# A change to a kernel

A Trainium2 kernel in raw Bass for eight cores. Each change is traced through the code before it is run; then its result is given, and at the end why.

## The inputs

From the reference program:

~~~python
D_MODEL = 1024
BATCH = 8
SEQ = 2048
DEPTH = 1
EPS = 1e-6
MLA_HEADS = 8
MLA_NOPE = 64
MLA_ROPE = 32
MLA_VDIM = 64
MLA_Q_RANK = 384
MLA_KV_RANK = 256
MLA_QK = MLA_NOPE + MLA_ROPE
MLA_WIDTH = MLA_HEADS * MLA_VDIM
ROPE_THETA = 10000.0
Q_BLOCK = 128
GLA_HEADS = 4
GLA_DK = D_MODEL // 2
GLA_DV = D_MODEL
GLA_HK = GLA_DK // GLA_HEADS
GLA_HV = GLA_DV // GLA_HEADS
GLA_GATE_RANK = 16
GLA_GATE_NORM = 16.0
GLA_CHUNK = 64
SPLITS = (MLA_Q_RANK, MLA_KV_RANK, MLA_ROPE, MLA_WIDTH,
          GLA_DK, GLA_DK, GLA_DV, GLA_GATE_RANK, GLA_DV,
          D_MODEL, D_MODEL)
D_IN = sum(SPLITS)
def setup_inputs(seed: int = 0) -> dict:
    key = jax.random.key(seed)
    ks = jax.random.split(key, 20)
    def w(k, shape, fan_in):
        return jax.random.normal(k, shape, jnp.float32) * fan_in ** -0.5
    def gain(k, shape):
        return 1.0 + 0.02 * jax.random.normal(k, shape, jnp.float32)
    x = jax.random.normal(ks[0], (BATCH, SEQ, D_MODEL), jnp.float32)
    positions = (jnp.arange(SEQ, dtype=jnp.int32)[None, :]
                 + jax.random.randint(ks[1], (BATCH, 1), 0, 64, dtype=jnp.int32))
    return {
        'x': x,
        'positions': positions,
        'g_in': gain(ks[2], (DEPTH, D_MODEL)),
        'w_in': w(ks[3], (DEPTH, D_MODEL, D_IN), D_MODEL),
        'g_q': gain(ks[4], (DEPTH, MLA_Q_RANK)),
        'w_uq': w(ks[5], (DEPTH, MLA_Q_RANK, MLA_HEADS * MLA_QK), MLA_Q_RANK),
        'g_kv': gain(ks[6], (DEPTH, MLA_KV_RANK)),
        'w_ukv': w(ks[7], (DEPTH, MLA_KV_RANK, MLA_HEADS * (MLA_NOPE + MLA_VDIM)), MLA_KV_RANK),
        'w_gla_gate': w(ks[8], (DEPTH, GLA_GATE_RANK, GLA_DK), GLA_GATE_RANK),
        'b_gla_gate': 0.01 * jax.random.normal(ks[9], (DEPTH, GLA_DK), jnp.float32),
        'g_gla': gain(ks[10], (DEPTH, GLA_HV)),
        'w_proj_mla': w(ks[11], (DEPTH, MLA_WIDTH, D_MODEL), MLA_WIDTH),
        'w_proj_gla': w(ks[12], (DEPTH, GLA_DV, D_MODEL), GLA_DV),
        'w_out': w(ks[13], (DEPTH, D_MODEL, D_MODEL), D_MODEL),
        'g_final': gain(ks[14], (D_MODEL,)),
    }
~~~

## The kernel

This version passes the check below. Parts that the changes do not touch are left out, as marked.

~~~python
import math
import numpy as np
import concourse.bass as bass
import concourse.mybir as mybir
from concourse.bass_utils import run_bass_kernel_spmd
F32 = mybir.dt.float32
BF16 = mybir.dt.bfloat16
I32 = mybir.dt.int32
AF = mybir.ActivationFunctionType
ALU = mybir.AluOpType
DSZ = {F32: 4, BF16: 2, I32: 4}
S = 2048
D = 1024
NT = 16
NC4 = 4
EPS = 1e-6
DIN = 6320
C_CQ, C_CKV, C_KR, C_ZM, C_QG, C_KG, C_VG, C_ALR, C_ZG, C_GM, C_GG = (
    0, 384, 640, 672, 1184, 1696, 2208, 3232, 3248, 4272, 5296)
NXB = 4
NPT = 3
UNITS = 40
SCALE = 96.0 ** -0.5
TWO_PI = 2 * math.pi
C1 = 6.28125
C2 = TWO_PI - C1
class Arena:
    def __init__(self, nc, nbytes):
        self.t = nc.alloc_sbuf_tensor("arena", [128, nbytes // 4], F32)
        self.nbytes = nbytes
        self.top = 0
        self.views = {F32: self.t}
    def at(self, off, dtype, n):
        sz = DSZ[dtype]
        assert off % 4 == 0 and off + n * sz <= self.nbytes, ("SBUF arena overflow", off, n * sz, self.nbytes)
        if dtype not in self.views:
            self.views[dtype] = self.t.bitcast(dtype)
        return self.views[dtype][:, off // sz: off // sz + n]
    def tile(self, dtype, n, align=64):
        off = (self.top + align - 1) // align * align
        self.top = off + n * DSZ[dtype]
        return self.at(off, dtype, n)
class Banks:
    def __init__(self, nc):
        self.full = [nc.alloc_semaphore(f"bank{b}_full") for b in range(8)]
        self.drained = [nc.alloc_semaphore(f"bank{b}_drained") for b in range(8)]
        self.n_full = [0] * 8
        self.n_drained = [0] * 8
        self.of = {}
    def take(self, key, b, drains=1, fills=1):
        before = self.n_drained[b]
        self.n_full[b] += fills
        self.n_drained[b] += drains
        self.of[key] = (b, self.n_full[b], before, self.n_drained[b])
class Engine:
    def __init__(self, e):
        self.e = e
        self.seen = {}
    def wait_ge(self, sem, value):
        if value > self.seen.get(sem.name, 0):
            self.seen[sem.name] = value
            self.e.wait_ge(sem, value)
BLOCKS = ("qg", "kg", "vg0", "vg1", "zg0", "zg1", "zm", "wpm", "gm0", "gm1", "pg0", "gg0", "pg1", "gg1", "wo0", "wo1")
def r3(ap, a):
    return ap.rearrange("p (a b) -> p a b", a=a)
def k3(dram2d):
    return dram2d.rearrange("(kc p) n -> p kc n", p=128)
PIECES = {"lat": 8, "sm": 8, "X1": 3, "X2": 3, "q": 3, "k": 2, "v": 4, "qg": 8, "kg": 8}
def group(key):
    n = PIECES[key[0]]
    return [("F", key, k) for k in range(n)]
def order_front():
    def lat(c, j, k0, k1):
        return group(("lat", c, j))[k0:k1]
    def tensor(s):
        c, i = s // 4 - 1, s % 4
        if c < 0:
            return {1: [("rtr", 0, 0), ("rtr", 0, 1)], 2: [("rtr", 1, 0), ("rtr", 1, 1), ("rtr", 2, 0), ("rtr", 2, 1)],
                    3: [("rtr", 3, 0), ("rtr", 3, 1)]}.get(s, [])
        if c > 3:
            return [("ones", 3, 3), ("ones", 3, 4)] + group(("v", 0, 1))
        if i == 0:
            return group(("sm", c)) + ([("ones", c - 1, 3), ("ones", c - 1, 4)] if c else []) + lat(c, 0, 0, 4)
        first = {9: ("q", 0, 0), 10: ("X1", 0), 11: ("X2", 0), 13: ("k", 0, 0), 14: ("v", 0, 0), 15: ("X1", 1),
                 17: ("q", 0, 1), 18: ("X2", 1), 19: ("k", 0, 1)}
        mine = group(first[s]) if s in first else []
        if i == 1:
            return lat(c, 0, 4, 8) + lat(c, 1, 0, 4) + mine + lat(c, 1, 4, 8)
        if i == 2:
            return lat(c, 2, 0, 6) + mine + [("ones", c, 0)] + lat(c, 2, 6, 8) + lat(c, 3, 0, 4) + [("ones", c, 1)]
        return lat(c, 3, 4, 8) + mine + [("ones", c, 2)] + lat(c, 4, 0, 8)
    def scalar(s):
        c, i = s // 4 - 1, s % 4
        out = {9: [("ev", ("q", 0, 0))], 15: [("ev", ("v", 0, 0))], 17: [("ev", ("q", 0, 1))], 20: [("ev", ("v", 0, 1))]}.get(s, [])
        if i == 0:
            return ([("sq", c - 1, 3), ("sq", c - 1, 4)] if c > 0 else []) + ([("norm", 3, 4)] if c > 3 else []) + out
        if i == 1:
            return ([("norm", c - 1, 4)] if c > 0 else []) + ([("sq", c, 0)] if c >= 0 else []) + out
        if c < 0:
            return out
        if i == 2:
            return [("alr", c), ("sq", c, 1)] + out
        return [("sq", c, 2)] + out + [("norm", c, 2)]
    def vector(s):
        c, i = s // 4 - 1, s % 4
        out = {10: [("ropeA", 0)], 11: [("ropeB", 0)], 12: [("ropeC", 0)], 14: [("ev", ("k", 0, 0))], 15: [("ropeA", 1)],
               18: [("ropeB", 1)], 19: [("ropeC", 1)], 20: [("ev", ("k", 0, 1))]}.get(s, [])
        if i == 0:
            return ([("nlat", c - 1, 2)] if c > 0 else []) + out + ([("nlat", 3, 4)] if c > 3 else [])
        if i == 1:
            return ([("kr", c)] if c >= 0 else []) + ([("nlat", c - 1, 4)] if c > 0 else []) + out
        if c < 0:
            return out
        return ([("krope", c)] if i == 2 else []) + out
    out = [("xs", 0), ("xn", 0), ("xs", 1), ("xn", 1), ("xt", 0), ("sin", 0), ("xs", 2)]
    for s in range(NT + 5):
# ... lines 117 to 125 left out
            act += scalar(s) + x3
        dve = vector(s)
        out += pe + act + dve[0:1] + x2 + dve[1:]
        if s < 4:
            out += [("rtc",) + g[1:] for g in pe if g[0] == "rtr"]
    return out
def attention_units():
    return [(p, c, hh, k) for p in range(4) for c in range(NC4) for hh in range(2) for k in range(2 * c + 2)]
N_QKG = (5, 7, 8, 12)
def order_attention():
    units = attention_units()
    qkg = [(w, l, c) for c in range(NC4) for l in range(4) for w in ("qg", "kg")]
    out = []
    fill, done, cost, total = [], 0, 0.0, 1.0
    def weight(u):
        p, c, hh, k = units[u]
        return 0.6 + 0.6 if k == 2 * c + 1 else 1.0
    ends = [v for v, (p, c, hh, k) in enumerate(units) if k == 2 * c + 1]
    for u in range(len(units) + 5):
        if u < len(units):
            if u % UNITS == 0:
                p = u // UNITS
                groups = []
                if p == 0:
                    for c in range(2, NC4):
                        groups += [("X1", c), ("X2", c), ("q", 0, c), ("k", 0, c), ("v", 0, c)]
                mine = [qkg.pop(0) for _ in range(N_QKG[p])]
                if p + 1 < 4:
                    for c in range(NC4):
                        groups += [("q", p + 1, c), mine.pop(0), ("k", p + 1, c), ("v", p + 1, c)]
                groups += mine
                out += fill[done:]
                fill, done, cost = [f for g in groups for f in group(g)], 0, 0.0
                total = sum(weight(v) for v in range(u, u + UNITS))
            out.append(("S", u))
        if u - 3 in ends:
            out.append(("rcp", ends.index(u - 3)))
        if 2 <= u < len(units) + 2:
            out.append(("PV", u - 2))
        if u - 4 in ends:
            out.append(("scale", ends.index(u - 4)))
        if u < len(units):
            cost += weight(u)
            until = min(len(fill), int(math.ceil(len(fill) * cost / total)))
            out += fill[done:until]
            done = until
    return out
def order_gates():
    chains = [(c, l) for c in range(NC4) for l in range(4)]
    out = []
    for i in range(2 * NT):
        out.append(("vg", i // 2, i % 2))
        if i % 2 == 0:
            j = i // 2
            out += [("gate",) + chains[j], ("gexp",) + chains[j], ("gln",) + chains[j], ("scan",) + chains[j]]
            if j > 0:
                out += [("gexps",) + chains[j - 1], ("gmul",) + chains[j - 1]]
    out += [("gexps",) + chains[-1], ("gmul",) + chains[-1]]
    return out
def order_gla():
    zg = [("zg", m, c) for c in range(NC4) for m in range(8)]
    zm = [("zm", m, c) for m in range(4) for c in range(NC4)]
    groups = zg + zm
    out = groups[:4] + [("kst", 0)]
    done = 4
    for i in range(2 * NT + 3):
        if done < len(groups):
            out.append(groups[done])
            done += 1
        if i + 1 < 2 * NT - 2:
            out.append(("kst", i + 1))
        if i < 2 * NT:
            out.append(("st0", i))
        if 0 <= i - 1 < 2 * NT:
            out.append(("st1", i - 1))
        if 0 <= i - 2 < 2 * NT:
            out.append(("st2a", i - 2))
        if 0 <= i - 3 < 2 * NT:
            out.append(("st2b", i - 3))
    return out + groups[done:]
def order_merge():
    return [(which, m, c) for which in ("ym", "yg") for m in range(8) for c in range(NC4)]
def build_program():
    nc = bass.Bass("TRN2", target_bir_lowering=False)
    def din(name, shape, dt=F32):
        return nc.dram_tensor(name, shape, dt, kind="ExternalInput").ap()
    x_d = din("x", [S, D])
    pos_d = din("pos", [128, NT], I32)
    gin_d = din("g_in", [1, D])
# ... lines 215 to 226 left out
    out_d = nc.dram_tensor("out", [S, D], F32, kind="ExternalOutput").ap()
    A = Arena(nc, 212736)
    psum = nc.alloc_psum_tensor("psum", [128, 4096], F32)
    psum_b = psum.bitcast(BF16)
    B = Banks(nc)
    def bank(i):
        return psum[:, i * 512:(i + 1) * 512]
    def bank2(i):
        return r3(psum[:, i * 512:(i + 2) * 512], 2)
    def bank_b(i):
        return psum_b[:, i * 1024:(i + 1) * 1024]
    hT = r3(A.tile(BF16, 8 * S), 8)
    slots = [A.tile(BF16, 4096) for _ in range(4)]
    off_oT = (A.top + 63) // 64 * 64
    oT = r3(A.tile(BF16, 4 * S), 4)
    junk = A.tile(BF16, D)
    ident_b = A.tile(BF16, 128)
    ident_f = A.tile(F32, 128)
    ones_b = A.tile(BF16, 128)
    maskb = A.tile(BF16, 128)
    mask01 = A.tile(BF16, 128)
    eps_t = A.tile(F32, 1)
    half_t = A.tile(F32, 1)
    mhalf = A.tile(F32, 2)
    lnq_t = A.tile(F32, 1)
    sign_t = A.tile(F32, 1)
    gq_t = A.tile(F32, 3)
    gkv_t = A.tile(F32, 2)
    ggl_t = A.tile(F32, 2)
    nbg_t = A.tile(F32, 4)
    dec = r3(A.tile(F32, 4 * NT), 4)
    posi = A.tile(I32, NT)
    posf = A.tile(F32, NT)
    freqrow = A.tile(F32, 16)
    st0 = A.tile(F32, 3 * NT)
    ss4 = [A.tile(F32, 6) for _ in range(2)]
# ... lines 263 to 265 left out
    o_cq, o_ckv, o_QR, o_wuq, o_wukv, o_qg, o_kg, o_end = 55296, 67584, 75776, 83968, 88576, 92672, 109056, 125440
    assert base + o_end <= A.nbytes, (base + o_end, A.nbytes)
    def at(off, dtype, n):
        return A.at(base + off, dtype, n)
    Qall = r3(at(o_Q, BF16, 4 * S), 4)
    alr = at(o_Q, F32, S)[96:128, :]
    wga = at(o_Q + 8192, F32, 512)[96:128, :]
    V = [r3(at(o_V + 6144 * i, BF16, NT * 192), NT) for i in range(2)]
    PT = [r3(at(o_PT + 2048 * i, BF16, 1024), 2) for i in range(NPT)]
# ... lines 275 to 278 left out
    QR = [at(o_QR + 4096 * i, BF16, S) for i in range(2)]
    wuq = r3(at(o_wuq, BF16, 3 * 768), 3)
    wukv = r3(at(o_wukv, BF16, 2 * 1024), 2)
    qgT = r3(at(o_qg, BF16, 4 * S), 4)
# ... lines 283 to 292 left out
    xs = [at(o_qg + 4096 * i, F32, D) for i in range(NXB)]
    xn = [at(o_kg + 2048 * i, BF16, D) for i in range(2)]
    gin_bc = at(o_kg + 4096, F32, D)
    ropet = [at(o_kg + 8192 + 2048 * i, F32, 512) for i in range(4)]
    gA = [at(o_K + 2048 * i, F32, 512) for i in range(2)]
    gB = [at(o_K + 4096 + 2048 * i, F32, 512) for i in range(2)]
    gC = [at(o_K + 8192 + 2048 * i, F32, 512) for i in range(2)]
# ... lines 300 to 319 left out
    UN = attention_units()
    FRONT, ATTN, GATES, GLA, MERGE = order_front(), order_attention(), order_gates(), order_gla(), order_merge()
    NU = len(UN)
    ENDS = [u for u, (p, c, hh, k) in enumerate(UN) if k == 2 * c + 1]
    def unit_n0(u):
        p, c, hh, k = UN[u]
        return 256 if k == 2 * c + 1 else 0
    def block_of(u):
        p, c, hh, k = UN[u]
        return (p * NC4 + c) * 2 + hh
    def block_ends(u):
        p, c, hh, k = UN[u]
        return k == 2 * c + 1
    n_misc = 0
    IN_FRONT = [st[1] for st in FRONT if st[0] == "F" and st[2] == 0]
    for st in FRONT + ATTN:
        if st[0] == "xt":
            B.take(st, 2)
        elif st[0] == "rtr":
            B.take(st, n_misc % 2)
            n_misc += 1
        elif st[0] == "ones" and st[2] in (0, 3):
            B.take(("norm",) + (st[1], (2, 4)[st[2] // 3]), 0)
        elif st[0] == "F" and st[2] == 0:
            if st[1][0] == "lat":
                B.take(st[1], 3 + st[1][2])
            elif st[1][0] == "sm":
                B.take(st[1], 1, drains=2)
            elif st[1] in IN_FRONT:
                B.take(st[1], 0 if st[1] in (("q", 0, 0), ("q", 0, 1), ("k", 0, 0)) else 1)
            else:
                B.take(st[1], n_misc % 2)
                n_misc += 1
# ... lines 353 to 358 left out
    for st in GATES:
# ... lines 360 to 365 left out
    for st in GLA:
        if st[0] in ("zg", "zm"):
# ... lines 368 to 379 left out
    for n, st in enumerate(MERGE):
# ... lines 381 to 383 left out
        for hf in range(2):
            B.take(("f", t, hf), 4 + hf + 2 * (t % 2))
    sem = nc.alloc_semaphore
    d_cq = [sem(f"d_cq{j}") for j in range(3)]
    d_ckv, d_sm = sem("d_ckv"), sem("d_sm")
    d_slot = [sem(f"d_slot{i}") for i in range(5)]
    d_wuq, d_wukv = sem("d_wuq"), sem("d_wukv")
    n_loads = [0] * 5
    W = {}
    def load(name, slot, after, kcn=8):
        n_loads[slot] += 1
        i = BLOCKS.index(name)
        W[name] = (slot, n_loads[slot], r3(slots[slot], kcn), slots[slot], wblk_d[i * 128:(i + 1) * 128, :], after)
# ... lines 397 to 413 left out
    g_const, v_const, g_vones, g_gcon = sem("g_const"), sem("v_const"), sem("g_vones"), sem("g_gcon")
    d_xs = [sem(f"d_xs{i}") for i in range(NXB)]
    d_gin, d_pos, d_small = sem("d_gin"), sem("d_pos"), sem("d_small")
    a_xss, g_xms, g_xrs, v_xn = sem("a_xss"), sem("g_xms"), sem("g_xrs"), sem("v_xn")
    v_ang, a_sin = sem("v_ang"), sem("a_sin")
    a_sq, p_ones, a_lln, a_lrs = sem("a_sq"), sem("p_ones"), sem("a_lln"), sem("a_lrs")
    v_w = sem("v_w")
    v_kr1, v_kr, v_qr = sem("v_kr1"), sem("v_kr"), sem("v_qr")
# ... lines 422 to 428 left out
        sem("a_gexp"), sem("a_gln"), sem("v_scan"), sem("a_dec"), sem("a_gB"), sem("a_gC"))
    v_qmul, v_kmul = sem("v_qmul"), sem("v_kmul")
    v_kst, a_sbf, a_oss, g_oms, g_ors = sem("v_kst"), sem("a_sbf"), sem("a_oss"), sem("g_oms"), sem("g_ors")
    v_zm, g_wg, v_yu, v_mT = sem("v_zm"), sem("g_wg"), sem("v_yu"), sem("v_mT")
    d_gfin = sem("d_gfin")
    d_wout = [sem("d_wout0"), sem("d_wout1")]
    d_xf = [sem(f"d_xf{i}") for i in range(NXB)]
    a_fss, a_fln, a_frs, v_oo = sem("a_fss"), sem("a_fln"), sem("a_frs"), sem("v_oo")
    d_out = [sem("d_out0"), sem("d_out1")]
    def full(key):
        b, n, _, _ = B.of[key]
        return B.full[b], n
    def drained(key):
        b, _, _, after = B.of[key]
        return B.drained[b], after
    def read_once(key):
        b, _, before, _ = B.of[key]
        return B.drained[b], before + 1
    LAST_O = [("O", 30), ("O", 31)]
    LAST_OT = ("ot", 2 * NT - 1)
    def sp_program(engine):
        e = Engine(engine)
        def load_x(t):
            engine.dma_start(out=xs[t % NXB], in_=x_d[t * 128:(t + 1) * 128, :]).then_inc(d_xs[t % NXB], 16)
        engine.dma_start(out=posi, in_=pos_d).then_inc(d_pos, 16)
        load_x(0)
        engine.dma_start(out=gin_bc, in_=gin_d.to_broadcast([128, D])).then_inc(d_gin, 16)
        for t in range(1, NXB):
            load_x(t)
        engine.dma_start(out=gq_t, in_=gq_d).then_inc(d_small, 16)
        engine.dma_start(out=gkv_t, in_=gkv_d).then_inc(d_small, 16)
        for t in range(NXB, NT):
            e.wait_ge(v_xn, t - NXB + 1)
# ... lines 462 to 474 left out
        for hf in range(2):
# ... lines 476 to 483 left out
        engine.dma_start(out=wga[16:32, :], in_=wgg_d).then_inc(d_wga, 16)
        engine.dma_start(out=nbg_t, in_=bgg_d).then_inc(d_gla, 16)
        engine.dma_start(out=ggl_t, in_=ggla_d).then_inc(d_gla, 16)
# ... lines 487 to 493 left out
        engine.dma_start(out=gfin_bc, in_=gfin_d.to_broadcast([128, D])).then_inc(d_gfin, 16)
# ... lines 495 to 509 left out
    def pool_program(engine):
        e = Engine(engine)
        TT = engine.tensor_tensor
        def load_slot(name):
            slot, _, _, dst, src, after = W[name]
            if after is not None:
                e.wait_ge(*full(after))
            engine.dma_start(out=dst, in_=src).then_inc(d_slot[slot], 16)
        engine.iota(iota_i, [[1, 128]], base=0, channel_multiplier=-1).then_inc(g_const, 1)
        for j in range(16):
            fj = float(np.float32(10000.0) ** np.float32(-j / 16.0))
            engine.memset(freqrow[:, j:j + 1], fj).then_inc(g_const, 1)
        engine.memset(eps_t, EPS).then_inc(g_const, 1)
        engine.memset(ones_b, 1.0).then_inc(g_const, 1)
        engine.memset(mhalf, -0.5).then_inc(g_const, 1)
        engine.memset(lnq_t, math.log(128.0 ** -0.5)).then_inc(g_const, 1)
        engine.memset(sign_t, 1.0).then_inc(g_const, 1)
        e.wait_ge(g_const, 22)
        engine.memset(sign_t[0:16, :], -1.0).then_inc(g_const, 1)
        engine.memset(V[0][:, :, 64:128], 1.0).then_inc(g_vones, 1)
        for st in FRONT:
            if st == ("xs", 2):
                engine.dma_start(out=slots[1][:, 2048:3072], in_=wsm_d).then_inc(d_sm, 16)
                for j in range(3):
                    engine.dma_start(out=slots[0][:, 1024 * j:1024 * (j + 1)], in_=wcq_d[:, 1024 * j:1024 * (j + 1)]).then_inc(d_cq[j], 16)
                engine.dma_start(out=slots[1][:, 0:2048], in_=wckv_d).then_inc(d_ckv, 16)
            elif st == ("xs", 6):
                engine.dma_start(out=wuq, in_=r3(wuq_d, 3)).then_inc(d_wuq, 16)
                engine.dma_start(out=wukv, in_=r3(wukv_d, 2)).then_inc(d_wukv, 16)
            elif st == ("xs", 14):
                load_slot("qg")
# ... lines 541 to 561 left out
        engine.tensor_scalar(out=nbg_t, in0=nbg_t, scalar1=-1.0, scalar2=None, op0=ALU.mult).then_inc(g_gcon, 1)
# ... lines 563 to 579 left out
        e.wait_ge(*drained(LAST_OT))
        load_slot("pg0")
        load_slot("gg0")
        def gains(name):
            slot, n, w = W[name][0:3]
            e.wait_ge(d_slot[slot], 16 * n)
            for par in range(2):
                half = w.rearrange("p (k two) n -> p k two n", two=2)[:, :, par, :]
                engine.tensor_scalar(out=half, in0=half, scalar1=ggl_t[:, par:par + 1], scalar2=None, op0=ALU.mult).then_inc(g_wg, 1)
        gains("pg0")
        e.wait_ge(v_zm, 16)
        for hf in range(2):
            i = BLOCKS.index(("wo0", "wo1")[hf])
            engine.dma_start(out=woutb[:, hf, :], in_=wblk_d[i * 128:(i + 1) * 128, :]).then_inc(d_wout[hf], 16)
        load_slot("gg1")
        load_slot("pg1")
        gains("pg1")
    def pe_program(engine):
        e = Engine(engine)
        def bank_free(key):
            b, _, before, _ = B.of[key]
            e.wait_ge(B.drained[b], before)
            return b
        def evacuated(key):
            e.wait_ge(*drained(key))
        def weights(name):
            slot, n, w = W[name][0:3]
            e.wait_ge(d_slot[slot], 16 * n)
            return w
        def last_of(key, mm):
            mm.then_inc(full(key)[0], 1)
        def hT_ready(c):
            for t in range(4 * c, 4 * c + 4):
                evacuated(("xt", t))
# ... lines 614 to 666 left out
                mm = engine.matmul(bank(b), lhsT=w[:, k, l * 128:(l + 1) * 128], rhs=hT[:, k, c * 512:(c + 1) * 512], start=(k == 0), stop=(k == 7))
            if k == PIECES[kind] - 1:
                last_of(key, mm)
        n_ones = 0
        for st in FRONT:
            if st[0] == "rtr":
                _, g, idx = st
# ... lines 674 to 689 left out
            elif st[0] == "ones":
                _, c, j = st
                fin = ("norm", c, 2 if j < 3 else 4)
                b = B.of[fin][0]
                e.wait_ge(g_const, 23)
                e.wait_ge(a_sq, 5 * c + j + 1)
                if j in (0, 3):
                    bank_free(fin)
# ... lines 698 to 700 left out
        for st in ATTN:
# ... lines 702 to 745 left out
        for st in GATES:
# ... lines 747 to 759 left out
        for st in GLA:
# ... lines 761 to 813 left out
        for st in MERGE:
# ... lines 815 to 817 left out
            b = bank_free(("y",) + st)
            if which == "ym":
                w = weights("wpm")
                e.wait_ge(v_zm, 16)
                for kc in range(4):
                    mm = engine.matmul(bank(b), lhsT=w[:, kc, m * 128:(m + 1) * 128], rhs=oT[:, kc, sl], start=(kc == 0), stop=(kc == 3))
            else:
                w = weights(("pg0", "pg1")[m // 4])
                e.wait_ge(g_wg, 2 * (m // 4) + 2)
                evacuated(LAST_OT)
                for kc in range(8):
                    mm = engine.matmul(bank(b), lhsT=w[:, kc, cols], rhs=zgT[:, kc, sl], start=(kc == 0), stop=(kc == 7))
# ... lines 830 to 843 left out
    def act_program(engine):
        e = Engine(engine)
        def filled(key):
            e.wait_ge(*full(key))
            return B.of[key][0]
        def evacuated(key):
            e.wait_ge(*drained(key))
        e.wait_ge(v_const, 4)
        e.wait_ge(g_const, 23)
        n_sq = 0
        for st in FRONT:
            if st[0] == "xs":
                t = st[1]
                e.wait_ge(d_xs[t % NXB], 16 * (t // NXB + 1))
# ... lines 858 to 891 left out
            elif st[0] == "alr":
                c = st[1]
                b = filled(("sm", c))
                e.wait_ge(*read_once(("sm", c)))
                engine.activation(out=alr[:, c * 512:(c + 1) * 512], in_=bank(b)[0:32, :], func=AF.Copy).then_inc(B.drained[b], 1)
            elif st[0] == "ev" and st[1][0] == "q":
                _, p, c = st[1]
                sl = slice(c * 512, (c + 1) * 512)
                b = filled(st[1])
                for h in range(2):
                    op = engine.activation(out=Qall[0:64, h, sl], in_=bank(b)[64 * h:64 * h + 64, :], func=AF.Copy)
                op.then_inc(B.drained[b], 1)
            elif st[0] == "ev" and st[1][0] == "v":
                _, p, c = st[1]
                e.wait_ge(g_vones, 1)
                b = filled(st[1])
                dst = V[0][:, 4 * c:4 * c + 4, :].rearrange("p t (s e) -> p t s e", s=3)[:, :, 0:3:2, :]
                engine.activation(out=dst, in_=bank(b).rearrange("p (t s e) -> p t s e", t=4, s=2), func=AF.Copy).then_inc(B.drained[b], 1)
        for st in ATTN:
            if st[0] == "S":
                u = st[1]
                n0 = unit_n0(u)
                b = filled(st)
# ... lines 915 to 938 left out
        for st in GATES:
# ... lines 940 to 967 left out
        for st in GLA:
# ... lines 969 to 1001 left out
        for n, st in enumerate(MERGE):
# ... lines 1003 to 1024 left out
    def dve_program(engine):
        e = Engine(engine)
        def filled(key):
            e.wait_ge(*full(key))
            return B.of[key][0]
        def evacuated(key):
            e.wait_ge(*drained(key))
        TT, TS, STT, CP = engine.tensor_tensor, engine.tensor_scalar, engine.scalar_tensor_tensor, engine.tensor_copy
        e.wait_ge(g_const, 1)
        TS(out=ident_f, in0=iota_i, scalar1=0, scalar2=None, op0=ALU.is_equal).then_inc(v_const, 1)
        e.wait_ge(v_const, 1)
        CP(out=ident_b, in_=ident_f).then_inc(v_const, 1)
        TS(out=maskb, in0=iota_i, scalar1=0, scalar2=-30000.0, op0=ALU.is_lt, op1=ALU.mult).then_inc(v_const, 1)
        TS(out=mask01, in0=iota_i, scalar1=0, scalar2=None, op0=ALU.is_ge).then_inc(v_const, 1)
# ... lines 1039 to 1044 left out
        TS(out=ang[0][:, 256:512], in0=ang[0][:, 0:256], scalar1=math.pi / 2, scalar2=None, op0=ALU.add).then_inc(v_ang, 1)
        e.wait_ge(v_ang, 3)
        TS(out=ang_i[2], in0=ang[0], scalar1=1.0 / TWO_PI, scalar2=None, op0=ALU.mult).then_inc(v_ang, 1)
# ... lines 1048 to 1054 left out
        TS(out=ang[2], in0=ang[0], scalar1=math.pi, scalar2=-TWO_PI, op0=ALU.is_gt, op1=ALU.mult)
        TS(out=ang[3], in0=ang[0], scalar1=-math.pi, scalar2=TWO_PI, op0=ALU.is_lt, op1=ALU.mult).then_inc(v_ang, 1)
# ... lines 1057 to 1061 left out
        TS(out=ang[1], in0=ang[0], scalar1=math.pi, scalar2=-math.pi, op0=ALU.min, op1=ALU.max).then_inc(v_ang, 1)
        def rope_first(c):
            sl = slice(c * 512, (c + 1) * 512)
            for idx in range(2):
                evacuated(("rtr", c, idx))
            if c > 0:
                e.wait_ge(v_qr, 2 * c)
            b = filled(("X1", c))
            TT(out=ropet[0], in0=bank(b), in1=cosT[:, sl], op=ALU.mult)
            TT(out=ropet[3], in0=bank(b), in1=sinT[:, sl], op=ALU.mult).then_inc(B.drained[b], 1)
        def rope_second(c):
            sl = slice(c * 512, (c + 1) * 512)
            b = filled(("X2", c))
            TT(out=ropet[1], in0=bank(b), in1=sinT[:, sl], op=ALU.mult)
            TT(out=ropet[2], in0=bank(b), in1=cosT[:, sl], op=ALU.mult).then_inc(B.drained[b], 1)
        def rope_sums(c):
            sl = slice(c * 512, (c + 1) * 512)
            evacuated(("X1", c))
            evacuated(("X2", c))
            TT(out=QR[0][:, sl], in0=ropet[0], in1=ropet[1], op=ALU.subtract).then_inc(v_qr, 1)
            TT(out=QR[1][:, sl], in0=ropet[2], in1=ropet[3], op=ALU.add).then_inc(v_qr, 1)
        def piece_done(key):
            kind = key[0]
            if kind == "X2":
                rope_first(key[1])
                rope_second(key[1])
                rope_sums(key[1])
            elif kind in ("q", "k"):
                _, p, c = key
                sl = slice(c * 512, (c + 1) * 512)
                if p >= 2:
                    e.wait_ge(p_pv, UNITS * (p - 1))
                dst = Qall if kind == "q" else Kall
                i = 2 * (p % 2)
                b = filled(key)
                CP(out=dst[0:64, i, sl], in_=bank(b)[0:64, :])
                CP(out=dst[0:64, i + 1, sl], in_=bank(b)[64:128, :]).then_inc(B.drained[b], 1)
            elif kind == "v":
                _, p, c = key
                e.wait_ge(g_vones, 1 + p % 2)
                if p >= 2:
                    e.wait_ge(p_pv, UNITS * (p - 1))
                b = filled(key)
                dst = V[p % 2][:, 4 * c:4 * c + 4, :].rearrange("p t (s e) -> p t s e", s=3)[:, :, 0:3:2, :]
                CP(out=dst, in_=bank(b).rearrange("p (t s e) -> p t s e", t=4, s=2)).then_inc(B.drained[b], 1)
            elif kind in ("qg", "kg"):
                _, l, c = key
                b = filled(key)
                dst = qgT if kind == "qg" else kgT
                CP(out=dst[:, l, c * 512:(c + 1) * 512], in_=bank(b)).then_inc(B.drained[b], 1)
        for st in FRONT:
            if st[0] == "rtc":
# ... lines 1114 to 1116 left out
            elif st[0] == "xn":
                t = st[1]
                rs = st0[:, 3 * t + 2:3 * t + 3]
                e.wait_ge(d_gin, 16)
                e.wait_ge(g_xrs, t + 1)
                if t >= 2:
                    filled(("xt", t - 2))
                STT(out=xn[t % 2], in0=xs[t % NXB], scalar=rs, in1=gin_bc, op0=ALU.mult, op1=ALU.mult).then_inc(v_xn, 1)
            elif st[0] == "nlat":
                _, c, j = st
                e.wait_ge(a_lrs, 2 * c + (1 if j == 2 else 2))
                for jj in range(3) if j == 2 else range(3, 5):
                    dst = (cqT[:, jj, :] if jj < 3 else ckvT[:, jj - 3, :])[:, c * 512:(c + 1) * 512]
                    b = filled(("lat", c, jj))
                    TT(out=dst, in0=bank(b), in1=rtmp[1 if j == 2 else 3], op=ALU.mult).then_inc(B.drained[b], 1)
                if (c, j) == (0, 2):
                    e.wait_ge(d_small, 32)
                    e.wait_ge(d_wuq, 16)
                    for k in range(3):
                        TS(out=wuq[:, k, :], in0=wuq[:, k, :], scalar1=gq_t[:, k:k + 1], scalar2=None, op0=ALU.mult).then_inc(v_w, 1)
                    e.wait_ge(d_wukv, 16)
                    for k in range(2):
                        TS(out=wukv[:, k, :], in0=wukv[:, k, :], scalar1=gkv_t[:, k:k + 1], scalar2=None, op0=ALU.mult).then_inc(v_w, 1)
            elif st[0] == "kr":
                c = st[1]
                sl = slice(c * 512, (c + 1) * 512)
# ... lines 1143 to 1146 left out
                    evacuated(("rtr", c, idx))
                TT(out=krt[0][0:48, :], in0=bank(b)[0:48, :], in1=cosT[0:48, sl], op=ALU.mult).then_inc(v_kr1, 1)
                TT(out=krt[1][0:48, :], in0=bank(b)[64:112, :], in1=sinT[64:112, sl], op=ALU.mult).then_inc(B.drained[b], 1)
            elif st[0] == "krope":
                c = st[1]
                e.wait_ge(v_kr1, c + 1)
                e.wait_ge(*read_once(("sm", c)))
                STT(out=krope[0:48, c * 512:(c + 1) * 512], in0=krt[1][0:48, :], scalar=sign_t[0:48, :], in1=krt[0][0:48, :], op0=ALU.mult, op1=ALU.add).then_inc(v_kr, 1)
            elif st[0] == "ropeA":
# ... lines 1156 to 1162 left out
        for st in ATTN:
# ... lines 1164 to 1168 left out
                e.wait_ge(a_rc, n_o + 1)
                TT(out=oT[vlo:vlo + 64, p, c * 512:(c + 1) * 512], in0=bank(b)[vlo:vlo + 64, :], in1=rc[n_o % 2][slo:slo + 64, :], op=ALU.mult).then_inc(B.drained[b], 1)
            elif st[0] == "F" and st[2] == PIECES[st[1][0]] - 1:
                piece_done(st[1])
        e.wait_ge(g_gcon, 4)
        for st in GATES:
            if st[0] == "vg" and evac[st] == "dve":
# ... lines 1176 to 1194 left out
        for st in GLA:
# ... lines 1196 to 1244 left out
                    evacuated(("zg", m, t // 4))
                zsl = zgT[:, 4 * p:4 * p + 4, tb]
                TT(out=zsl, in0=r3(bank_b(b)[:, 0:512], 4), in1=zsl, op=ALU.mult).then_inc(B.drained[b], 1)
        for n, st in enumerate(MERGE):
            which, m, c = st
            sl = slice(c * 512, (c + 1) * 512)
            evacuated(("g",) + st)
            b = filled(("y",) + st)
            if which == "ym":
                STT(out=mT[:, m, sl], in0=yt[n % 2], scalar=1.0, in1=bank(b), op0=ALU.add, op1=ALU.mult).then_inc(B.drained[b], 1)
# ... lines 1255 to 1281 left out
_NC_CACHE = {}
# ... lines 1283 to 1294 left out
    wuq = f(w_uq).reshape(384, 8, 96)
    wuq = np.concatenate([wuq[:, :, 0:64].reshape(384, 512), wuq[:, :, 64:80].reshape(384, 128), wuq[:, :, 80:96].reshape(384, 128)], axis=1)
    wukv = f(w_ukv).reshape(256, 8, 2, 64).transpose(0, 2, 1, 3).reshape(256, 1024)
    wpm, wpg, wo = f(w_proj_mla).reshape(512, D), f(w_proj_gla).reshape(D, D), f(w_out).reshape(D, D)
    def rows(w):
        k, n = w.shape
        return np.ascontiguousarray(w.reshape(k // 128, 128, n).transpose(1, 0, 2).reshape(128, k // 128 * n))
# ... lines 1302 to 1329 left out
~~~

## The check

Each version is built for the chip and then run in the instruction-level simulator with its race detector on. The run must end, and the outputs must be finite and agree with the reference within bounds. A version can fail by a data race, a semaphore race, a deadlock, NaN or inf, wrong values, a read of memory that it has not written, or a refusal by the build. The simulator fills memory that was never written with NaN and refuses most reads of bytes that still belong to an earlier tile. The race detector takes semaphore waits and drains, with what follows from them, as order. Queue order serves between TensorE's matmuls and transposes, except in the row-tile case below; on another engine it does not order a compute instruction's write after an earlier compute instruction's read, whatever the distance. It also counts as data races, when nothing orders them, two engines on one PSUM bank and 32-partition quadrant, reads included; two matmuls from different row tiles of one tiling mode into one bank and quadrant; and two Pool instructions in which different Q7 cores both read or both write the same 16 partitions, the cores being counted from each operand's start partition. A wait on an engine's compute instruction covers its earlier compute instructions. Most reads of SBUF or PSUM bytes last written under another tensor's name are refused, padding included.

## Change 1, to the kernel above

~~~diff
--- before.py
+++ after.py
@@ -75,12 +75,12 @@
     def tensor(s):
         c, i = s // 4 - 1, s % 4
         if c < 0:
-            return {1: [("rtr", 0, 0), ("rtr", 0, 1)], 2: [("rtr", 1, 0), ("rtr", 1, 1), ("rtr", 2, 0), ("rtr", 2, 1)],
-                    3: [("rtr", 3, 0), ("rtr", 3, 1)]}.get(s, [])
+            return [("rtr", s - 1, 0), ("rtr", s - 1, 1)] if s > 0 else []
         if c > 3:
-            return [("ones", 3, 3), ("ones", 3, 4)] + group(("v", 0, 1))
+            qg = group(("qg", 0, 0))
+            return qg[0:4] + [("ones", 3, 3), ("ones", 3, 4)] + qg[4:8] + group(("v", 0, 1))
         if i == 0:
-            return group(("sm", c)) + ([("ones", c - 1, 3), ("ones", c - 1, 4)] if c else []) + lat(c, 0, 0, 4)
+            return group(("sm", c)) + ([("ones", c - 1, 3), ("ones", c - 1, 4)] if c else [("rtr", 3, 0), ("rtr", 3, 1)]) + lat(c, 0, 0, 4)
         first = {9: ("q", 0, 0), 10: ("X1", 0), 11: ("X2", 0), 13: ("k", 0, 0), 14: ("v", 0, 0), 15: ("X1", 1),
                  17: ("q", 0, 1), 18: ("X2", 1), 19: ("k", 0, 1)}
         mine = group(first[s]) if s in first else []
@@ -91,7 +91,7 @@
         return lat(c, 3, 4, 8) + mine + [("ones", c, 2)] + lat(c, 4, 0, 8)
     def scalar(s):
         c, i = s // 4 - 1, s % 4
-        out = {9: [("ev", ("q", 0, 0))], 15: [("ev", ("v", 0, 0))], 17: [("ev", ("q", 0, 1))], 20: [("ev", ("v", 0, 1))]}.get(s, [])
+        out = {9: [("ev", ("q", 0, 0))], 15: [("ev", ("v", 0, 0))], 17: [("ev", ("q", 0, 1))], 20: [("ev", ("qg", 0, 0)), ("ev", ("v", 0, 1))]}.get(s, [])
         if i == 0:
             return ([("sq", c - 1, 3), ("sq", c - 1, 4)] if c > 0 else []) + ([("norm", 3, 4)] if c > 3 else []) + out
         if i == 1:
@@ -106,7 +106,7 @@
         out = {10: [("ropeA", 0)], 11: [("ropeB", 0)], 12: [("ropeC", 0)], 14: [("ev", ("k", 0, 0))], 15: [("ropeA", 1)],
                18: [("ropeB", 1)], 19: [("ropeC", 1)], 20: [("ev", ("k", 0, 1))]}.get(s, [])
         if i == 0:
-            return ([("nlat", c - 1, 2)] if c > 0 else []) + out + ([("nlat", 3, 4)] if c > 3 else [])
+            return ([("nlat", c - 1, 2)] if c > 0 else []) + ([("gains",)] if s == 8 else []) + out + ([("nlat", 3, 4)] if c > 3 else [])
         if i == 1:
             return ([("kr", c)] if c >= 0 else []) + ([("nlat", c - 1, 4)] if c > 0 else []) + out
         if c < 0:
@@ -126,15 +126,15 @@
             act += scalar(s) + x3
         dve = vector(s)
         out += pe + act + dve[0:1] + x2 + dve[1:]
-        if s < 4:
+        if s < 5:
             out += [("rtc",) + g[1:] for g in pe if g[0] == "rtr"]
     return out
 def attention_units():
     return [(p, c, hh, k) for p in range(4) for c in range(NC4) for hh in range(2) for k in range(2 * c + 2)]
-N_QKG = (5, 7, 8, 12)
+N_QKG = (7, 6, 7, 11)
 def order_attention():
     units = attention_units()
-    qkg = [(w, l, c) for c in range(NC4) for l in range(4) for w in ("qg", "kg")]
+    qkg = [(w, l, c) for c in range(NC4) for l in range(4) for w in ("qg", "kg")][1:]
     out = []
     fill, done, cost, total = [], 0, 0.0, 1.0
     def weight(u):
@@ -146,13 +146,15 @@
             if u % UNITS == 0:
                 p = u // UNITS
                 groups = []
+                mine = [qkg.pop(0) for _ in range(N_QKG[p])]
                 if p == 0:
                     for c in range(2, NC4):
-                        groups += [("X1", c), ("X2", c), ("q", 0, c), ("k", 0, c), ("v", 0, c)]
-                mine = [qkg.pop(0) for _ in range(N_QKG[p])]
+                        groups += [("X1", c), mine.pop(0), ("X2", c), mine.pop(0), ("q", 0, c), ("k", 0, c)]
+                        groups += ([mine.pop(0)] if c == 2 else []) + [("v", 0, c)]
                 if p + 1 < 4:
                     for c in range(NC4):
-                        groups += [("q", p + 1, c), mine.pop(0), ("k", p + 1, c), ("v", p + 1, c)]
+                        groups += [("q", p + 1, c)] + mine[0:1] + [("k", p + 1, c), ("v", p + 1, c)]
+                        mine = mine[1:]
                 groups += mine
                 out += fill[done:]
                 fill, done, cost = [f for g in groups for f in group(g)], 0, 0.0
@@ -184,7 +186,7 @@
     return out
 def order_gla():
     zg = [("zg", m, c) for c in range(NC4) for m in range(8)]
-    zm = [("zm", m, c) for m in range(4) for c in range(NC4)]
+    zm = [("zm", m, c) for c in range(NC4) for m in range(4)]
     groups = zg + zm
     out = groups[:4] + [("kst", 0)]
     done = 4
@@ -293,6 +295,8 @@
     xs = [at(o_qg + 4096 * i, F32, D) for i in range(NXB)]
     xn = [at(o_kg + 2048 * i, BF16, D) for i in range(2)]
     gin_bc = at(o_kg + 4096, F32, D)
+    gin_row = at(o_kg + 8192, F32, D)[0:1, :]
+    ones_row = at(o_kg + 12288, F32, 128)[0:1, :]
     ropet = [at(o_kg + 8192 + 2048 * i, F32, 512) for i in range(4)]
     gA = [at(o_K + 2048 * i, F32, 512) for i in range(2)]
     gB = [at(o_K + 4096 + 2048 * i, F32, 512) for i in range(2)]
@@ -331,6 +335,8 @@
         p, c, hh, k = UN[u]
         return k == 2 * c + 1
     n_misc = 0
+    for hf in range(2):
+        B.take(("gin", hf), 3 + hf)
     IN_FRONT = [st[1] for st in FRONT if st[0] == "F" and st[2] == 0]
     for st in FRONT + ATTN:
         if st[0] == "xt":
@@ -346,7 +352,7 @@
             elif st[1][0] == "sm":
                 B.take(st[1], 1, drains=2)
             elif st[1] in IN_FRONT:
-                B.take(st[1], 0 if st[1] in (("q", 0, 0), ("q", 0, 1), ("k", 0, 0)) else 1)
+                B.take(st[1], 2 if st[1][0] == "qg" else 0 if st[1] in (("q", 0, 0), ("q", 0, 1), ("k", 0, 0)) else 1)
             else:
                 B.take(st[1], n_misc % 2)
                 n_misc += 1
@@ -429,7 +435,7 @@
         sem("a_gexp"), sem("a_gln"), sem("v_scan"), sem("a_dec"), sem("a_gB"), sem("a_gC"))
     v_qmul, v_kmul = sem("v_qmul"), sem("v_kmul")
     v_kst, a_sbf, a_oss, g_oms, g_ors = sem("v_kst"), sem("a_sbf"), sem("a_oss"), sem("g_oms"), sem("g_ors")
-    v_zm, g_wg, v_yu, v_mT = sem("v_zm"), sem("g_wg"), sem("v_yu"), sem("v_mT")
+    v_zm, v_wg, v_yu, v_mT = sem("v_zm"), sem("v_wg"), sem("v_yu"), sem("v_mT")
     d_gfin = sem("d_gfin")
     d_wout = [sem("d_wout0"), sem("d_wout1")]
     d_xf = [sem(f"d_xf{i}") for i in range(NXB)]
@@ -451,8 +457,8 @@
         def load_x(t):
             engine.dma_start(out=xs[t % NXB], in_=x_d[t * 128:(t + 1) * 128, :]).then_inc(d_xs[t % NXB], 16)
         engine.dma_start(out=posi, in_=pos_d).then_inc(d_pos, 16)
+        engine.dma_start(out=gin_row, in_=gin_d).then_inc(d_gin, 16)
         load_x(0)
-        engine.dma_start(out=gin_bc, in_=gin_d.to_broadcast([128, D])).then_inc(d_gin, 16)
         for t in range(1, NXB):
             load_x(t)
         engine.dma_start(out=gq_t, in_=gq_d).then_inc(d_small, 16)
@@ -521,10 +527,11 @@
             engine.memset(freqrow[:, j:j + 1], fj).then_inc(g_const, 1)
         engine.memset(eps_t, EPS).then_inc(g_const, 1)
         engine.memset(ones_b, 1.0).then_inc(g_const, 1)
+        engine.memset(ones_row, 1.0).then_inc(g_const, 1)
         engine.memset(mhalf, -0.5).then_inc(g_const, 1)
         engine.memset(lnq_t, math.log(128.0 ** -0.5)).then_inc(g_const, 1)
         engine.memset(sign_t, 1.0).then_inc(g_const, 1)
-        e.wait_ge(g_const, 22)
+        e.wait_ge(g_const, 23)
         engine.memset(sign_t[0:16, :], -1.0).then_inc(g_const, 1)
         engine.memset(V[0][:, :, 64:128], 1.0).then_inc(g_vones, 1)
         for st in FRONT:
@@ -533,7 +540,7 @@
                 for j in range(3):
                     engine.dma_start(out=slots[0][:, 1024 * j:1024 * (j + 1)], in_=wcq_d[:, 1024 * j:1024 * (j + 1)]).then_inc(d_cq[j], 16)
                 engine.dma_start(out=slots[1][:, 0:2048], in_=wckv_d).then_inc(d_ckv, 16)
-            elif st == ("xs", 6):
+            elif st == ("xs", 8):
                 engine.dma_start(out=wuq, in_=r3(wuq_d, 3)).then_inc(d_wuq, 16)
                 engine.dma_start(out=wukv, in_=r3(wukv_d, 2)).then_inc(d_wukv, 16)
             elif st == ("xs", 14):
@@ -580,20 +587,12 @@
         e.wait_ge(*drained(LAST_OT))
         load_slot("pg0")
         load_slot("gg0")
-        def gains(name):
-            slot, n, w = W[name][0:3]
-            e.wait_ge(d_slot[slot], 16 * n)
-            for par in range(2):
-                half = w.rearrange("p (k two) n -> p k two n", two=2)[:, :, par, :]
-                engine.tensor_scalar(out=half, in0=half, scalar1=ggl_t[:, par:par + 1], scalar2=None, op0=ALU.mult).then_inc(g_wg, 1)
-        gains("pg0")
         e.wait_ge(v_zm, 16)
         for hf in range(2):
             i = BLOCKS.index(("wo0", "wo1")[hf])
             engine.dma_start(out=woutb[:, hf, :], in_=wblk_d[i * 128:(i + 1) * 128, :]).then_inc(d_wout[hf], 16)
         load_slot("gg1")
         load_slot("pg1")
-        gains("pg1")
     def pe_program(engine):
         e = Engine(engine)
         def bank_free(key):
@@ -667,6 +666,11 @@
                 mm = engine.matmul(bank(b), lhsT=w[:, k, l * 128:(l + 1) * 128], rhs=hT[:, k, c * 512:(c + 1) * 512], start=(k == 0), stop=(k == 7))
             if k == PIECES[kind] - 1:
                 last_of(key, mm)
+        e.wait_ge(g_const, 24)
+        e.wait_ge(d_gin, 16)
+        for hf in range(2):
+            b = bank_free(("gin", hf))
+            last_of(("gin", hf), engine.matmul(bank(b), lhsT=ones_row, rhs=gin_row[:, hf * 512:(hf + 1) * 512], start=True, stop=True))
         n_ones = 0
         for st in FRONT:
             if st[0] == "rtr":
@@ -691,7 +695,7 @@
                 _, c, j = st
                 fin = ("norm", c, 2 if j < 3 else 4)
                 b = B.of[fin][0]
-                e.wait_ge(g_const, 23)
+                e.wait_ge(g_const, 24)
                 e.wait_ge(a_sq, 5 * c + j + 1)
                 if j in (0, 3):
                     bank_free(fin)
@@ -818,12 +822,12 @@
             b = bank_free(("y",) + st)
             if which == "ym":
                 w = weights("wpm")
-                e.wait_ge(v_zm, 16)
+                e.wait_ge(v_zm, 4 * c + 4)
                 for kc in range(4):
                     mm = engine.matmul(bank(b), lhsT=w[:, kc, m * 128:(m + 1) * 128], rhs=oT[:, kc, sl], start=(kc == 0), stop=(kc == 3))
             else:
                 w = weights(("pg0", "pg1")[m // 4])
-                e.wait_ge(g_wg, 2 * (m // 4) + 2)
+                e.wait_ge(v_wg, 2 * (m // 4) + 2)
                 evacuated(LAST_OT)
                 for kc in range(8):
                     mm = engine.matmul(bank(b), lhsT=w[:, kc, cols], rhs=zgT[:, kc, sl], start=(kc == 0), stop=(kc == 7))
@@ -848,9 +852,27 @@
             return B.of[key][0]
         def evacuated(key):
             e.wait_ge(*drained(key))
+        def copied(key):
+            b = filled(key)
+            if key[0] == "q":
+                sl = slice(key[2] * 512, (key[2] + 1) * 512)
+                for h in range(2):
+                    op = engine.activation(out=Qall[0:64, h, sl], in_=bank(b)[64 * h:64 * h + 64, :], func=AF.Copy)
+            elif key[0] == "v":
+                c = key[2]
+                e.wait_ge(g_vones, 1)
+                dst = V[0][:, 4 * c:4 * c + 4, :].rearrange("p t (s e) -> p t s e", s=3)[:, :, 0:3:2, :]
+                op = engine.activation(out=dst, in_=bank(b).rearrange("p (t s e) -> p t s e", t=4, s=2), func=AF.Copy)
+            else:
+                e.wait_ge(v_xn, NT)
+                op = engine.activation(out=qgT[:, key[1], key[2] * 512:(key[2] + 1) * 512], in_=bank(b), func=AF.Copy)
+            op.then_inc(B.drained[b], 1)
         e.wait_ge(v_const, 4)
-        e.wait_ge(g_const, 23)
+        e.wait_ge(g_const, 24)
         n_sq = 0
+        for hf in range(2):
+            b = filled(("gin", hf))
+            engine.activation(out=gin_bc[:, hf * 512:(hf + 1) * 512], in_=bank(b), func=AF.Copy).then_inc(B.drained[b], 1)
         for st in FRONT:
             if st[0] == "xs":
                 t = st[1]
@@ -894,21 +916,12 @@
                 b = filled(("sm", c))
                 e.wait_ge(*read_once(("sm", c)))
                 engine.activation(out=alr[:, c * 512:(c + 1) * 512], in_=bank(b)[0:32, :], func=AF.Copy).then_inc(B.drained[b], 1)
-            elif st[0] == "ev" and st[1][0] == "q":
-                _, p, c = st[1]
-                sl = slice(c * 512, (c + 1) * 512)
-                b = filled(st[1])
-                for h in range(2):
-                    op = engine.activation(out=Qall[0:64, h, sl], in_=bank(b)[64 * h:64 * h + 64, :], func=AF.Copy)
-                op.then_inc(B.drained[b], 1)
-            elif st[0] == "ev" and st[1][0] == "v":
-                _, p, c = st[1]
-                e.wait_ge(g_vones, 1)
-                b = filled(st[1])
-                dst = V[0][:, 4 * c:4 * c + 4, :].rearrange("p t (s e) -> p t s e", s=3)[:, :, 0:3:2, :]
-                engine.activation(out=dst, in_=bank(b).rearrange("p (t s e) -> p t s e", t=4, s=2), func=AF.Copy).then_inc(B.drained[b], 1)
+            elif st[0] == "ev" and st[1][0] in ("q", "v", "qg"):
+                copied(st[1])
         for st in ATTN:
-            if st[0] == "S":
+            if st[0] == "F" and st[1][0] in ("q", "v") and st[1][1] == 0 and st[2] == PIECES[st[1][0]] - 1:
+                copied(st[1])
+            elif st[0] == "S":
                 u = st[1]
                 n0 = unit_n0(u)
                 b = filled(st)
@@ -1083,7 +1096,6 @@
         def piece_done(key):
             kind = key[0]
             if kind == "X2":
-                rope_first(key[1])
                 rope_second(key[1])
                 rope_sums(key[1])
             elif kind in ("q", "k"):
@@ -1117,7 +1129,8 @@
             elif st[0] == "xn":
                 t = st[1]
                 rs = st0[:, 3 * t + 2:3 * t + 3]
-                e.wait_ge(d_gin, 16)
+                for hf in range(2):
+                    evacuated(("gin", hf))
                 e.wait_ge(g_xrs, t + 1)
                 if t >= 2:
                     filled(("xt", t - 2))
@@ -1129,14 +1142,6 @@
                     dst = (cqT[:, jj, :] if jj < 3 else ckvT[:, jj - 3, :])[:, c * 512:(c + 1) * 512]
                     b = filled(("lat", c, jj))
                     TT(out=dst, in0=bank(b), in1=rtmp[1 if j == 2 else 3], op=ALU.mult).then_inc(B.drained[b], 1)
-                if (c, j) == (0, 2):
-                    e.wait_ge(d_small, 32)
-                    e.wait_ge(d_wuq, 16)
-                    for k in range(3):
-                        TS(out=wuq[:, k, :], in0=wuq[:, k, :], scalar1=gq_t[:, k:k + 1], scalar2=None, op0=ALU.mult).then_inc(v_w, 1)
-                    e.wait_ge(d_wukv, 16)
-                    for k in range(2):
-                        TS(out=wukv[:, k, :], in0=wukv[:, k, :], scalar1=gkv_t[:, k:k + 1], scalar2=None, op0=ALU.mult).then_inc(v_w, 1)
             elif st[0] == "kr":
                 c = st[1]
                 sl = slice(c * 512, (c + 1) * 512)
@@ -1147,6 +1152,14 @@
                     evacuated(("rtr", c, idx))
                 TT(out=krt[0][0:48, :], in0=bank(b)[0:48, :], in1=cosT[0:48, sl], op=ALU.mult).then_inc(v_kr1, 1)
                 TT(out=krt[1][0:48, :], in0=bank(b)[64:112, :], in1=sinT[64:112, sl], op=ALU.mult).then_inc(B.drained[b], 1)
+            elif st[0] == "gains":
+                e.wait_ge(d_small, 32)
+                e.wait_ge(d_wuq, 16)
+                for k in range(3):
+                    TS(out=wuq[:, k, :], in0=wuq[:, k, :], scalar1=gq_t[:, k:k + 1], scalar2=None, op0=ALU.mult).then_inc(v_w, 1)
+                e.wait_ge(d_wukv, 16)
+                for k in range(2):
+                    TS(out=wukv[:, k, :], in0=wukv[:, k, :], scalar1=gkv_t[:, k:k + 1], scalar2=None, op0=ALU.mult).then_inc(v_w, 1)
             elif st[0] == "krope":
                 c = st[1]
                 e.wait_ge(v_kr1, c + 1)
@@ -1169,7 +1182,10 @@
                 e.wait_ge(a_rc, n_o + 1)
                 TT(out=oT[vlo:vlo + 64, p, c * 512:(c + 1) * 512], in0=bank(b)[vlo:vlo + 64, :], in1=rc[n_o % 2][slo:slo + 64, :], op=ALU.mult).then_inc(B.drained[b], 1)
             elif st[0] == "F" and st[2] == PIECES[st[1][0]] - 1:
-                piece_done(st[1])
+                if st[1][0] == "X1":
+                    rope_first(st[1][1])
+                elif not (st[1][0] in ("q", "v") and st[1][1] == 0):
+                    piece_done(st[1])
         e.wait_ge(g_gcon, 4)
         for st in GATES:
             if st[0] == "vg" and evac[st] == "dve":
@@ -1245,9 +1261,19 @@
                     evacuated(("zg", m, t // 4))
                 zsl = zgT[:, 4 * p:4 * p + 4, tb]
                 TT(out=zsl, in0=r3(bank_b(b)[:, 0:512], 4), in1=zsl, op=ALU.mult).then_inc(B.drained[b], 1)
+        def gains(name):
+            slot, n, w = W[name][0:3]
+            e.wait_ge(d_slot[slot], 16 * n)
+            for par in range(2):
+                half = w.rearrange("p (k two) n -> p k two n", two=2)[:, :, par, :]
+                TS(out=half, in0=half, scalar1=ggl_t[:, par:par + 1], scalar2=None, op0=ALU.mult).then_inc(v_wg, 1)
         for n, st in enumerate(MERGE):
             which, m, c = st
             sl = slice(c * 512, (c + 1) * 512)
+            if st == ("ym", 2, 0):
+                gains("pg0")
+            elif st == ("yg", 2, 0):
+                gains("pg1")
             evacuated(("g",) + st)
             b = filled(("y",) + st)
             if which == "ym":
~~~

### Trace

1. The hunks, in order.
- `order_front.tensor`: `rtr` one chunk per step, chunk 3 at s=8... corrected: at i=0 of c=0, s=4; group `("qg",0,0)` added at s=20.
- `scalar`: `ev` for that qg. `vector`: `("gains",)` at s=8. `rtc` up to s<5.
- `N_QKG` becomes (7,6,7,11), first qkg item dropped, pass-0 fill interleaves X1/X2 with qg/kg. `order_gla`: zm by chunk.
- `gin_row`, `ones_row` at o_kg+8192 and +12288; `("gin",hf)` on banks 3, 4; qg on bank 2.
- `g_wg` becomes `v_wg`; SP loads `gin_row`; Pool adds a memset (g_const 24), moves the wuq load to xs 8, loses `gains`.
- PE adds two gin matmuls; ym waits v_zm 4c+4; ACT gets `copied` and writes `gin_bc`; DVE runs rope_first at X1, gets gains for wuq and for pg.

2. g_const counts: iota 1, freqrow 16, eps, ones_b, ones_row, mhalf, lnq, sign make 23, then sign[0:16] makes 24. Pool waits 23, PE and ACT wait 24. The counts agree.

3. Gin broadcast. `engine.matmul(bank(b), lhsT=ones_row, rhs=gin_row[...])` is fp32, K=1, M=128, N=512: one bank, legal by the Trainium skill's PSUM page (512 fp32 per matmul). ones_row is covered by g_const 24, gin_row by d_gin 16. ACT drains banks 3 and 4 after `filled`; DVE waits `evacuated(("gin", hf))` before reading gin_bc. lat(0,0) waits drained[3]≥1, so ACT's and DVE's increments on that semaphore are ordered. Is gin_row overwritten early? ropet[0..2] share its bytes, but rope_first waits for X1, a later PE group, so the matmul's reads are covered. The place of `ang` is left out.

4. qg(0,0) in FRONT. Bank 2 was last used by xt, and the take comes after those. ACT writes qgT[:,0,0:512], bytes o_qg..+1024, which are xs[0]. `e.wait_ge(v_xn, NT)` needs 16 increments, one per xn; each xn waits g_xrs, hence on ACT's own square. The old readers are ordered. The piece's start is left out.

5. wuq gains at s=8: loads are issued at xs 8, DVE waits d_small 32, d_wuq 16 and d_wukv 16, still five v_w increments, before q at s=9. No cycle is seen, since Pool's issue needs nothing from that step.

6. Merge. zm now goes by chunk, so v_zm reaching 4c+4 covers m=0..3 of chunk c, given one increment per zm group in order. v_wg gives 2 after pg0, 4 after pg1, against waits 2 and 4. gains("pg0") runs at ym (2,0), before any yg; gains("pg1") at yg (2,0), before m=4. ggl_t was covered by g_gcon 4 on DVE. Nothing fails here.

7. Pass-0 fill. `[1:]` leaves kg0, qg1, kg1, qg2, kg2, qg3, kg3 of chunk 0. By the new loop:
- c=2: X1, kg(0,0), X2, qg(1,0), q, k, kg(1,0), v: 3+8+3+8+3+2+8+4 = 39 pieces.
- c=3: X1 (pieces 40-42), qg(2,0) (43-50), X2 (51-53), kg(2,0) (54-61), q, k, v to 70.
- next-pass groups with two leftovers: 52 more, 122 in all.
By u=11 the cost is 12.8 of 41.6, so 38 pieces; the last v(0,2) piece comes after S(12) and before PV(12) at u=14. By u=23 74 pieces are out, past 70, so chunk 3 is ready for S(24).

8. Where do the kg writes land? The lines defining kgT are left out, but the region o_kg..o_end is 125440−109056 = 16384 bytes, exactly 4·2048·2, and step indexing `kgT[:, l, c*512:...]` fits r3 with rows of 4096 bytes. Then l=0 covers xn, l=1 covers gin_bc, l=2 covers ropet[0] and ropet[1], l=3 covers ropet[2] and ropet[3]. kg(0,0) overwrites xn[0] bytes: PE reads there precede its own full increment. kg(1,0) overwrites gin_bc bytes: the last xn incremented v_xn, which xt on PE consumed before. Both close.

9. kg(2,0) writes bytes o_kg+8192..9216, the first half of ropet[0]. Its last reader is `TT(out=QR[0][:, sl], in0=ropet[0], in1=ropet[1], op=ALU.subtract).then_inc(v_qr, 1)` of rope_sums(3), bringing v_qr to 7. Both are DVE instructions, and the check does not take queue order for a write after an earlier read there. What orders them?
- DVE waits before the copy: only `filled(("kg",2,0))`, a PE increment.
- PE's bank: misc takes start at n_misc=8, X1(2) on 0, alternating; X2(3) is the eleventh, on 0, kg(2,0) the twelfth, on 1. Its bank_free waits for qg(2,0)'s drain, a DVE copy that stands before rope_second and rope_sums.
- X2(3)'s drain is on rope_second's second TT, also before rope_sums. The next bank-0 group, q(0,3), follows kg(2,0).

10. Could some other DVE result be waited on in between? Pieces by cost: u=16 cost 17.8 gives 53, so X2(3) ends there; u=19 cost 21 gives 62, so kg(2,0) ends there. Block ends are units 11 and 17. scale for 11 is at u=15, before X2(3); scale for 17 is at u=21, after kg(2,0). So DVE does nothing between rope_sums(3) and the kg copy, and no PE wait can name a later DVE increment. S(17)..S(19) are chunk 2 units, which need the chunk-2 rope, v_qr up to 6. v_qr 7 or 8 matters only to chunk 3, S(24) on. The `e.wait_ge(v_qr, 2 * c)` wait in rope_first(3) asks only for 6. Part of `piece` is left out; no printed line there waits on v_qr.

11. In the old order pass 0 took qg0, kg0, qg1, kg1, qg2, so kg(2,0) came in pass 1, after chunk 3's score matmuls had needed the roped queries. The new order removes that distance and with it that path.

12. Weighing: the gin broadcast, the qg move, the counters and the merge reordering close. The copy for kg(2,0) over ropet[0], with the rope_sums(3) read before it on the same engine and no semaphore between, does not close on the printed lines; it is independent of schedule. The forecast is a data race on SBUF between those two DVE instructions. The main doubt is the left-out part of `piece`.

Verdict before the run: it fails with a data race (chance of passing: 12 in 100).

### Result

The version deadlocked.

~~~text
DeadlockException: Deadlock detected!
simulate(): machine quiescent with 5 timeline(s) still parked — deadlock:
  Core 0: PE waits for ACT, ACT waits for PE.
  Core 0: PE is stuck at I-157 (EventSemaphore, just before kernel.py:683): bank1_drained (Sem109) is 3 and must be >= 5. ACT I-4886 (Activation, kernel.py:918) would add 1, but comes 9 instructions after I-4877, where ACT is stuck; 120 more instructions would add to it.
  Core 0: ACT is stuck at I-4877 (EventSemaphore, just before kernel.py:902): bank3_full (Sem103) is 1 and must be >= 2. PE I-171 (Matmult, kernel.py:629) would add 1, but comes 14 instructions after I-157, where PE is stuck; 55 more instructions would add to it.
  Core 0: SP is stuck at I-8374 (EventSemaphore, just before kernel.py:458): v_xn (Sem142) is 7 and must be >= 8. DVE I-6636 (TensorScalarPtr, kernel.py:1137) would add 1, but comes 8 instructions after I-6628, where DVE is stuck; 8 more instructions would add to it.
  Core 0: DVE is stuck at I-6628 (EventSemaphore, just before kernel.py:1128): bank1_full (Sem101) is 4 and must be >= 5. PE I-161 (Matmult, kernel.py:683) would add 1, but comes 4 instructions after I-157, where PE is stuck; 115 more instructions would add to it.
  Core 0: PL is stuck at I-8144 (EventSemaphore, just before kernel.py:553): a_xss (Sem139) is 8 and must be >= 9. ACT I-4881 (Activation, kernel.py:881) would add 1, but comes 4 instructions after I-4877, where ACT is stuck; 7 more instructions would add to it.
~~~

## Trying a fix

PE, just before line 683, needs bank1_drained 5 and has 3. On bank 1, ("rtr",0,1), ("rtr",1,1) and ("rtr",2,1) drain once each; ("sm",0), with drains=2, now precedes ("rtr",3,1), making its `before` 5. Sm(0)'s drains are kr(0) on DVE and alr(0) on ACT. ACT stands at sq(0,0), likely line 902, needing bank3_full 2 from lat(0,0), queued behind ("rtr",3,1). DVE, likely in rtc(3,1), needs bank1_full 5 and stands before kr(0). The `else [("rtr", 3, 0), ("rtr", 3, 1)]` after the sm group set this off. The rtr pair must precede sm(0); reordering within step 4 keeps the move and the bank map. The patch also closes step 9's separate race with a v_qr wait.

~~~diff
--- before.py
+++ after.py
@@ -81,5 +81,5 @@
             return qg[0:4] + [("ones", 3, 3), ("ones", 3, 4)] + qg[4:8] + group(("v", 0, 1))
         if i == 0:
-            return group(("sm", c)) + ([("ones", c - 1, 3), ("ones", c - 1, 4)] if c else [("rtr", 3, 0), ("rtr", 3, 1)]) + lat(c, 0, 0, 4)
+            return ([] if c else [("rtr", 3, 0), ("rtr", 3, 1)]) + group(("sm", c)) + ([("ones", c - 1, 3), ("ones", c - 1, 4)] if c else []) + lat(c, 0, 0, 4)
         first = {9: ("q", 0, 0), 10: ("X1", 0), 11: ("X2", 0), 13: ("k", 0, 0), 14: ("v", 0, 0), 15: ("X1", 1),
                  17: ("q", 0, 1), 18: ("X2", 1), 19: ("k", 0, 1)}
@@ -1120,4 +1120,6 @@
                 _, l, c = key
                 b = filled(key)
+                if kind == "kg" and l >= 2:
+                    e.wait_ge(v_qr, 2 * NC4)
                 dst = qgT if kind == "qg" else kgT
                 CP(out=dst[:, l, c * 512:(c + 1) * 512], in_=bank(b)).then_inc(B.drained[b], 1)
~~~

Now ("rtr",3,1) needs bank1_drained 3, which is already reached, and sm(0) needs 4, which rtc(3,1) supplies before kr(0). Every kg group with l of 2 or 3 follows rope_sums(3), so v_qr has all 8 counts ahead of the new wait and it cannot lock. The risks are hidden orders in the left-out front loop, another overlap of reused bytes, and the late slot loads behind gains("pg1"). A pass is somewhat likelier than not. Chance of passing: 68 in 100.

The patched version passed the check.

The run confirms that the ring is gone; the patched version was not run on a chip. The reordered return cures the deadlock. It keeps the step s=4 but gives up issuing `group(("sm", 0))` ahead of chunk 3's `rtr`; another bank in the `rtr` branch of the takes would be another place to mend. The `v_qr` hunk was never tested alone, so neither the race nor its need is proven. Where the tries say likely, they guess at left-out lines.

## Why change 1 failed

The rule comes from `take` and `bank_free`: a group waits for all drains of every group taken before it on its bank, and FRONT order sets that order. A drain may therefore not stand behind anything that needs a later instruction of the waiting PE. Before the change chunk 3's `rtr` came at s=3, ahead of `sm(0)`, and waited only for the drains of earlier `rtr` groups.

The waits are in the code, and the Trainium skill's page on debugging hangs names unsatisfiable semaphore waits as a cause of hangs, so a chip would hang too.

The trace in hindsight. No step counted bank 1's drains in FRONT; step 9 followed banks 0 and 1 only through the groups of ATTN. Step 1 listed the move of chunk 3's `rtr` to s=4, and no later step took it up; step 12's weighing leaves it out, and its verdict forecasts a data race where the run deadlocked. Step 5's "No cycle is seen" looked only at Pool and the weight loads. The printed `drains=2`, `n_misc % 2`, and `[("alr", c), ("sq", c, 1)]` behind `("sq", c, 0)` pointed to the ring; the wait of `sq` on the `lat` group is on left-out lines and had to be inferred.

The race of steps 9 to 11 is a separate matter. Its piece counts (53 at u=16, 62 at u=19, 122 in all) and banks recount correctly, and the overlap of `kgT` with `ropet[0]` was sound on the stated region size. The failing run stopped in FRONT, before ATTN, so that race was never reached and stays only likely. The patched version waits for `v_qr` at `2 * NC4` for `kg` with l of 2 or more, and no run took the new ATTN order without that wait.

Step 3 has a slip that decides nothing: `gin_row` shares its 4096 bytes with `ropet[0]` and `ropet[1]` only, while `ropet[2]` begins where `ones_row` does.

To carry over. When a change moves a group past another on the same PSUM bank, recompute the drain count it now waits for, and check that every drainer is queued ahead of anything that needs a later instruction of the waiting engine.
